# A change to a kernel

A Trainium2 kernel in raw Bass. Each change is traced through the code before it is run; then its result is given, and at the end why.

## The inputs

From the reference program:

~~~python
D_MODEL = 1024
BATCH = 1
SEQ = 512
DEPTH = 2
CONF_WIDTH = 512
CONF_KERNEL = 31
SC_WIDTH = 512
SC_KERNEL = 3
MLA_HEADS = 8
QK_NOPE = 64
QK_ROPE = 32
V_HEAD = 64
Q_LORA = 384
KV_LORA = 256
MLA_WIDTH = MLA_HEADS * V_HEAD
ROPE_THETA = 10000.0
Q_BLOCK = 128
N_BRANCH = 3
LN_EPS = 1e-5
RMS_EPS = 1e-6
DEEPNORM_ALPHA = (2 * DEPTH) ** 0.25
DEEPNORM_BETA = (8 * DEPTH) ** -0.25
ADA_SCALE = 0.5
IN_SIZES = (2 * CONF_WIDTH, CONF_WIDTH, 3 * SC_WIDTH, SC_WIDTH, Q_LORA, KV_LORA, QK_ROPE, MLA_WIDTH, N_BRANCH * D_MODEL)
D_IN = 2 * CONF_WIDTH + CONF_WIDTH + 3 * SC_WIDTH + SC_WIDTH + Q_LORA + KV_LORA + QK_ROPE + MLA_WIDTH + N_BRANCH * D_MODEL
CTX_LEN = 256
GRID_W = 64
N_MIXERS = 2
EXPAND = 2
D_INNER = EXPAND * D_MODEL
MLSTM_HEADS = 4
MLSTM_HEAD_DIM = D_INNER // MLSTM_HEADS
CHUNK = 64
CONV_K = 3
FOURIER_GROUPS = 8
FOURIER_GROUP_DIM = D_INNER // FOURIER_GROUPS
N_MLSTM_LAYERS = (DEPTH + 1) // 2
N_FOURIER_LAYERS = DEPTH // 2
EPS = 1e-6
H = MLSTM_HEADS
def setup_inputs(seed=0):
    out = dict(first_inputs(seed))
    for name, value in second_inputs(seed + 1).items():
        if name != "x":
            out[name + "_2"] = value
    return out
def setup_inputs(seed=0):
    import zlib
    import numpy as np
    out = dict(_drawn_inputs(seed))
    spreads = {}
    factors = {'b_ada': 8.0,
     'conv_a_w': 2.808,
     'conv_a_b': 8.0,
     'ln_a_g': 8.0,
     'ln_a_b': 8.0,
     'q_norm_g': 8.0,
     'kv_norm_g': 8.0,
     'w_uq': 8.0,
     'w_ukv': 4.372,
     'w_c_out': 4.558,
     'm_conv_b_2': 3.446,
     'm_b_i_2': 8.0}
    for name, (base, spread) in spreads.items():
        noise = np.random.default_rng([zlib.crc32(name.encode()), seed]).standard_normal(out[name].shape)
        drawn = base * np.exp(spread * noise) if base else spread * noise
        out[name] = __import__('jax').numpy.asarray(drawn.astype(out[name].dtype))
    for name, factor in factors.items():
        out[name] = (out[name] * factor).astype(out[name].dtype)
    return out
~~~

## The kernel

This version passes the check below. Parts that the changes do not touch are left out, as marked.

~~~python
from contextlib import ExitStack
import numpy as np
import concourse.bass as bass
from concourse import mybir
F32 = mybir.dt.float32
F32R = mybir.dt.float32r
I32 = mybir.dt.int32
ACT = mybir.ActivationFunctionType
ALU = mybir.AluOpType
AX = mybir.AxisListType.X
D = 1024
KT = D // 128
S = 512
L1 = 2
# ... lines 15 to 22 left out
SM_SCALE = (NOPE + ROPE) ** -0.5
# ... lines 24 to 37 left out
RING = 3
# ... lines 39 to 42 left out
PER_LAYER = 87
# ... lines 44 to 80 left out
def program(nc, io, known):
    ctx = ExitStack()
    with ctx:
        base = (nc.sbuf_base + 63) // 64 * 64
        names = [0]
        def at(offset, shape, dtype=F32):
# ... lines 87 to 91 left out
        R_H, R_U, R_W = 0, 16 * KB, 48 * KB
        R_ADA, R_L, R_B = 84 * KB, 92 * KB, 122 * KB
        R_T, R_Q, R_V, R_C = 138 * KB, 148 * KB, 180 * KB, 196 * KB
        T = 2 * KB
        x = at(R_H, [128, KT, S])
        uH, uL = at(R_U, [128, KT, S], F32R), at(R_U + 16 * KB, [128, KT, S], F32R)
# ... lines 98 to 114 left out
        q_lat, kv_lat = at(R_L, [128, 3, S]), at(R_L + 3 * T, [128, 2, S])
# ... lines 116 to 122 left out
        x_old = at(R_B, [128, KT, S])
        tmp = [at(R_T + T * i, [128, S]) for i in range(5)]
        b_pad = at(R_L + 9 * T, [128, TAPS_B - 1 + S])
        qf, kf = at(R_Q, [128, HEADS, S]), at(R_Q + 16 * KB, [128, HEADS, S])
        mH, mL = at(R_Q, [128, KT, S], F32R), at(R_Q + 16 * KB, [128, KT, S], F32R)
        sq_t = (tmp[0], tmp[1], tmp[4])
# ... lines 129 to 134 stand in the diff
        rope = at(R_C, [128, S])
        ident, mask, ones = (at(R_C + T + 512 * i, [128, 128]) for i in range(3))
        vec = at(R_C + 2 * T, [128, NVEC])
# ... lines 138 to 147 left out
        rs, eps_x, spare = at(o_small + 224, [128, 4]), at(o_small + 256, [128, 1]), at(o_small + 288, [128, 1])
# ... lines 149 to 156 left out
        banks = [ctx.enter_context(nc.psum_tensor(f"bank{i}", [128, 512], F32)) for i in range(8)]
        x_park = nc.dram_tensor("x_park", [KT, 128, S], F32, kind="Internal").ap()
        pe_done, act_done, dve_done = sem("pe_done"), sem("act_done"), sem("dve_done")
        weights_hi, weights_lo = sem("weights_hi"), sem("weights_lo")
        raw_landed = [sem(f"raw_landed{i}") for i in range(RING)]
        ada_landed = [sem(f"ada_landed{i}") for i in range(ADA_RING)]
        shift_landed, scale_landed = ([[sem(f"{n}_landed{g}{half}") for half in range(2)] for g in range(4)] for n in ("shift", "scale"))
# ... lines 164 to 240 left out
        for h in range(MH):
# ... lines 242 to 246 left out
            elif more:
# ... lines 248 to 263 left out
        def X_BANK(h, c): return (PAIR_A, PAIR_B, PAIR_C, PAIR_A)[c] if h == 0 else PAIR_B if (h, c) == (1, 1) else PAIR_C
        V_BANK = (6, 7, 2, 3, 6, 7)
        W_BANK = (0, 1, 6, 7)
# ... lines 267 to 272 stand in the diff
        P, A, Dn = cp.when, ca.when, cd.when
        def V(name, l=0, j=0, n=1):
            return vec[:, VEC[name, l] + j:VEC[name, l] + j + n]
        block = ctx.enter_context(nc.Block())
        def B_QL(l): return PER_LAYER * l
        def B_KVL(l): return PER_LAYER * l + 3
# ... lines 279 to 286 left out
        def B_O(l): return PER_LAYER * l + 79
# ... lines 288 to 309 left out
        def _(sp):
            def first_block(b):
                sp.dma_start(raw_of(b)[:], io["blocks"][b]).then_inc(own_landed if b in own_raw else raw_landed[b % RING], 16)
            def first_shift(g, half):
                tiles = io["w_ada"][8 * (g // 2) + 4 * half:8 * (g // 2) + 4 * half + 4].rearrange("t p c -> p t c")
                sp.dma_start(ada_first[g][SHIFT][half][:], tiles[:, :, W_ADA * (g % 2):W_ADA * (g % 2 + 1)]).then_inc(shift_landed[g][half], 16)
            def first_x(j):
                sp.dma_start(x[:, j, :], io["x"][j]).then_inc(x_landed[j], 16)
            def first_scale(g, half):
                tiles = io["w_ada"][16 + 8 * (g // 2) + 4 * half:16 + 8 * (g // 2) + 4 * half + 4].rearrange("t p c -> p t c")
                sp.dma_start(ada_first[g][SCALE][half][:], tiles[:, :, W_ADA * (g % 2):W_ADA * (g % 2 + 1)]).then_inc(scale_landed[g][half], 16)
# ... lines 321 to 377 left out
        def _(pool):
# ... lines 379 to 392 left out
            def key_rope_low(b):
                pool.wait_ge(weights_hi, b + 1)
                high, raw = (w[:].rearrange("p (t c) -> p t c", c=128) for w in (hi_of(b), raw_of(b)))
                for t in (0, KT // 2):
                    tiles = slice(t, t + KT // 2)
# ... lines 398 to 440 left out
        def _(act):
            split = [0]
            def split_to(n):
                while split[0] < min(n, NBLOCKS):
                    b = split[0]
                    if b in own_raw:
                        act.wait_ge(own_landed, 16)
                    elif b % RING == 0 and b:
                        act.wait_ge(raw_landed[0], 16 * (b // RING))
                    else:
                        act.wait_ge(raw_landed[b % RING], 16 * (b // RING + 1))
                    if b - RING in GATE_BLOCKS:
                        act.wait_ge(dve_done, Dn("gate_w", GATE_BLOCKS[b - RING]))
                    elif b >= 2 * RING:
                        act.wait_ge(pe_done, P("block", b - (2 * RING if b < 3 * RING else RING)))
                    if b in UKV_BLOCKS:
                        act.activation(w_hi[b % RING][:].rearrange("p (t h c) -> p t h c", t=2, h=HEADS),
                                       by_head(w_raw[b % RING]).rearrange("p h t c -> p t h c"), ACT.Copy).then_inc(weights_hi, 1)
                    else:
                        act.activation(hi_of(b)[:], raw_of(b)[:], ACT.Copy).then_inc(weights_hi, 1)
                    split[0] += 1
            def first_scale(half):
                tiles = io["w_ada"][16 + 4 * half:16 + 4 * half + 4].rearrange("t p c -> p t c")
                act.dma_start(ada_first[0][SCALE][half][:], tiles[:, :, 0:W_ADA]).then_inc(scale_landed[0][half], 16)
# ... lines 465 to 475 left out
            act.activation(c_t[:], c_in[:], ACT.Tanh, scale=0.5).then_inc(act_done, a("c_tanh"))
# ... lines 477 to 482 left out
            def root_ahead():
                act.activation(spare[:], eps_rms[:], ACT.Sqrt).then_inc(act_done, a())
            def layer_out(l, j):
                act.wait_ge(dve_done, Dn(l, "x_norm", j))
                act.activation(x[:, j, :], x[:, j, :], ACT.Identity, bias=V("ln_b", l, j)).then_inc(act_done, a(l, "y", j))
            def u_high(l, j):
# ... lines 489 to 491 left out
                act.activation(uH[:, j, :], tmp[U_TMP[j % 3]][:], ACT.Identity, bias=scale1[:, 1, j:j + 1]).then_inc(act_done, a(l, "uH", j))
            def norm_squares(tiles, js, cols, label, tmp=tmp, ready=None):
                for j in js:
# ... lines 495 to 499 left out
                    act.activation(tmp[j % n][:, 0:cols], tiles[:, j, :], ACT.Square).then_inc(act_done, a(*label, "sq", j))
            def summed_square(label, ring, j, ready):
# ... lines 502 to 505 left out
                act.activation(ring[j % n][:], x[:, j, :], ACT.Square).then_inc(act_done, a(*label, "sq", j))
            def norm_std(cols, n, label, tmp=tmp, bank=3):
# ... lines 508 to 510 left out
                act.activation(tmp[2][:, 0:cols], banks[bank][:, 0:cols], ACT.Sqrt, bias=eps_rms[:], scale=1.0 / (128 * n))\
                    .then_inc(act_done, a(*label, "std"))
            def norm_high(hi, j, cols, shift, label, tmp=tmp):
                act.wait_ge(dve_done, Dn(*label, "scaled", j))
                act.activation(hi[:, j, :], tmp[3 + j % 2][:, 0:cols], ACT.Identity, bias=shift).then_inc(act_done, a(*label, "uH", j))
            def x_source(l, i): return io["x"][i] if l == 0 else x_park[i]
# ... lines 517 to 525 stand in the diff
                    act.activation(dst, bank, func, **kw).then_inc(act_done, a(*label))
                    if step is not None:
                        split_to(step + 1 + RING)
                def square(dst, src, label, j, free):
                    if free is not None:
                        act.wait_ge(pe_done, P(*free))
# ... lines 532 to 549 stand in the diff
                    root_ahead()
                    split_to(2 * RING + 1)
# ... lines 552 to 558 stand in the diff
                for j in range(3):
# ... lines 560 to 565 stand in the diff
                act.activation(tmp[4][64:128, :], banks[7][0:64, :], ACT.Copy).then_inc(act_done, a(l, "k_rope_low"))
# ... lines 567 to 572 stand in the diff
                        for j in range(2):
                            act.wait_ge(dve_done, Dn(l, "kn", j))
                            act.activation(knH[:, j, :], kv_lat[:, j, :], ACT.Copy).then_inc(act_done, a(l, "knH", j))
                for h in range(HEADS):
# ... lines 577 to 579 left out
                    if h == 3:
                        split_to(B_UQ(l) + RING + 3)
                for t in range(4):
                    evac(v_tok[:, t, :], banks[KV_BANK[t % 2]][:], (l, "v", t), None)
                split_to(B_UKV(l) + 2 + RING)
                unit, scored = [0], [0]
                def exp_unit():
# ... lines 587 to 595 left out
                    act.activation(prob[:, u % 2, 0:n], banks[3 + u % 2][:, 0:n], ACT.Exp, bias=nb[:, u % 2:u % 2 + 1],
                                   scale=SM_SCALE, accum_out=rs[:, u % 4:u % 4 + 1]).then_inc(act_done, a(l, "exp", u))
                def scale_unit(u):
                    n = (UNITS[u][0] + 1) * 128
                    act.wait_ge(dve_done, Dn(l, "rsum", u))
                    act.activation(prob[:, u % 2, 0:n], prob[:, u % 2, 0:n], ACT.Copy, scale=ri[:, u % 2:u % 2 + 1]).then_inc(act_done, a(l, "scaled", u))
# ... lines 602 to 632 left out
                for j in range(NA):
                    def mid(j=j):
# ... lines 635 to 637 left out
                        act.activation(tmp[j % 2][:], banks[0][:], ACT.Tanh, scale=0.5).then_inc(act_done, a(l, "a2", j))
# ... lines 639 to 645 left out
                for j in range(NA):
                    for k, name in enumerate(("xb", "gc", "gb", "bg")):
                        def mid(j=j, k=k, name=name):
# ... lines 649 to 653 left out
                            if name == "bg":
# ... lines 655 to 658 left out
                                act.activation(tmp[0][:], banks[k % 2][:], ACT.Tanh, scale=0.5).then_inc(act_done, a(l, "bg", j))
# ... lines 660 to 663 left out
                for j in range(NA):
                    def mid(j=j):
# ... lines 666 to 670 left out
                        act.activation(tmp[0][:], banks[j % 2][:], ACT.Tanh, scale=0.5).then_inc(act_done, a(l, "ag", j))
                        split_to(B_AG(l) + j + 1 + RING)
                    units(24 + j, mid)
                for j in range(NA):
                    def mid(j=j):
                        act.wait_ge(pe_done, P(l, "cg", j))
                        act.wait_ge(dve_done, Dn(l, "csilu", j - 1) if j else Dn(l, "ag", NA - 1))
                        act.activation(tmp[0][:], banks[j % 2][:], ACT.Tanh, scale=0.5).then_inc(act_done, a(l, "cg", j))
# ... lines 679 to 683 left out
                def c_high(j):
# ... lines 685 to 687 left out
                    act.activation(cH[:, j, :], c_silu[:, j, :], ACT.Copy, scale=0.5).then_inc(act_done, a(l, "cH", j))
                def merge_gate(j, k):
# ... lines 690 to 693 left out
                    else:
                        act.wait_ge(dve_done, Dn(l, "mL", j - 2))
# ... lines 696 to 699 left out
                for j in range(NA):
                    act.wait_ge(dve_done, Dn(l, "a_cent", j))
                    act.activation(a_sq_t[j], a_acc[:, j, :], ACT.Square).then_inc(act_done, a(l, "a_sq", j))
                o_pair(15)
                act.wait_ge(pe_done, P(l, "a_sq", NA - 1))
                act.activation(tmp[2][:, 0:128], banks[3][:, 0:128], ACT.Sqrt, bias=eps_ln[:], scale=1.0 / WA).then_inc(act_done, a(l, "a_std"))
# ... lines 706 to 709 left out
                for j in range(NA):
# ... lines 711 to 716 left out
                    act.activation(tmp[j % 2][:], a_acc[:, j, :], ACT.Tanh, scale=0.5).then_inc(act_done, a(l, "a_tanh", j))
                merge_gate(0, 2)
                for j in range(NA):
                    act.wait_ge(dve_done, Dn(l, "a_out", j))
                    act.activation(aH[:, j, :], a_acc[:, j, :], ACT.Copy, scale=0.25).then_inc(act_done, a(l, "aH", j))
# ... lines 722 to 727 left out
                for q in range(4):
                    for n in range(6 if q else 0):
                        merge_gate(2 * q + n // 3, n % 3)
                        if l == L1 - 1 and q == 1:
# ... lines 732 to 734 left out
                    for n in range(6):
                        act.wait_ge(pe_done, P(l, "yb", 2 * q + n // 3, n % 3))
                        split_to(B_Y(l) + 9 * q + 6 + (n + 1) // 2 + RING)
                        if n >= 4:
                            c = n - 4
# ... lines 740 to 746 stand in the diff
                        act.wait_ge(pe_done, P(l, "yb", KT - 1, 2))
                        for i in range(KT // 2, KT):
                            act.dma_start(x_old[:, i, :], x_source(l, i)).then_inc(x_back, 16)
                    if l < L1 - 1:
                        continue
# ... lines 752 to 758 left out
                        norm_std(CTX, KT, ("nc",), ctx_tmp, 4)
                    if j in (5, 6):
# ... lines 761 to 767 stand in the diff
                        act.wait_ge(pe_done, P(l, "x_sq", j - 3))
                    act.activation(sq_t[j % 3][:], x[:, j, :], ACT.Square).then_inc(act_done, a(l, "x_sq", j))
                if l == L1 - 1:
                    for i in CONTEXT_PART[7]:
                        norm_high(cH2, i, CTX, ada[:, 3, i:i + 1], ("nc",), ctx_tmp)
                act.wait_ge(pe_done, P(l, "x_sq", KT - 1))
                act.activation(tmp[2][:, 0:128], banks[3][:, 0:128], ACT.Sqrt, bias=eps_x[:], scale=1.0 / D).then_inc(act_done, a(l, "x_std"))
            for j in range(KT):
                act.wait_ge(dve_done, Dn(L1 - 1, "x_norm", j))
                if j >= 3:
                    act.wait_ge(pe_done, P("n0", "sq", j - 3))
                act.activation(sq_t[j % 3][:], x[:, j, :], ACT.Square, bias=V("ln_b", L1 - 1, j)).then_inc(act_done, a("n0", "sq", j))
            norm_std(S, KT, ("n0",), bank=5)
            split_to(AB["gates", 0] + 1 + RING)
            for j in range(KT // 2):
                layer_out(L1 - 1, j)
            for j in range(KT):
                norm_high(uH, j, S, ada[:, 2, j:j + 1], ("n0",))
                if j + KT // 2 < KT:
                    layer_out(L1 - 1, j + KT // 2)
# ... lines 788 to 870 left out
            for h in range(MH):
# ... lines 872 to 906 left out
                for e in range(NC):
                    act.wait_ge(pe_done, P("k", h, e))
                    latents, context = KEY_BANK[e % 2]
                    act.activation(kH[:, e, CTX:], banks[latents][:], ACT.Copy, scale=DH ** -0.5).then_inc(act_done, a("kH", h, e))
                    act.activation(kH[:, e, 0:CTX], banks[context][:, 0:CTX], ACT.Copy, scale=DH ** -0.5).then_inc(act_done, a("kcH", h, e))
# ... lines 912 to 939 left out
                for i in range(4):
                    score_out(h, i)
                    if i == 0:
# ... lines 943 to 945 left out
                        act.activation(g_e[0:8, :], g_e[0:8, :], ACT.Ln, bias=ones[0:8, 0:1]).then_inc(act_done, a("g_ln"))
# ... lines 947 to 949 left out
            act.activation(m_cols[:, :, 2:4, :], m_cols[:, :, 2:4, :], ACT.Exp, scale=-1.0).then_inc(act_done, a("guard"))
# ... lines 951 to 955 left out
            for h in range(MH):
# ... lines 957 to 962 left out
                def weights_dir(i):
# ... lines 964 to 966 left out
                    for k in range(2):
                        bias = m_cols[:, i, k, 4 * k + h:4 * k + h + 1]
                        act.activation(w_dir[:, k, d0:d1], w_dir[:, k, d0:d1], ACT.Exp, bias=bias).then_inc(act_done, a())
# ... lines 970 to 1060 left out
            def fz_evac(g):
# ... lines 1062 to 1064 left out
                act.activation(f_b[:], banks[5][:, 0:HP], ACT.Copy, scale=V("not_first")).then_inc(act_done, a("f_b", g))
                if g + 1 == FG:
                    half_out()
                for c in range(2):
# ... lines 1069 to 1073 left out
                    act.activation(f_s[c][:], banks[c][:], ACT.Tanh, scale=0.5).then_inc(act_done, a("fz", g, c))
                    split_to(B_FZ(g) + c + 1 + RING)
            def fy_high(g):
                for c in range(2):
# ... lines 1078 to 1081 left out
                    act.activation(fyH[:, 2 * g + c, :], f_s[c][:], ACT.Copy, scale=0.5).then_inc(act_done, a("fyH", g, c))
            def half_out():
                act.wait_ge(dve_done, Dn("half_y"))
                act.activation(half_yH[:], half_t[:], ACT.Copy, scale=0.5).then_inc(act_done, a("half_yH"))
# ... lines 1086 to 1110 left out
        def _(dve):
            def wd(*label):
                dve.wait_ge(dve_done, Dn(*label) if label else cd.n)
            def wa(*label):
                dve.wait_ge(act_done, A(*label))
            def wp(*label):
                dve.wait_ge(pe_done, P(*label))
# ... lines 1118 to 1121 left out
            def low_of(scale, dst, src, hi, *label):
                dve.scalar_tensor_tensor(dst, src, scale, hi.bitcast(F32), ALU.mult, ALU.subtract).then_inc(dve_done, d(*label))
            dve.memset(ones[:], 1.0).then_inc(dve_done, d())
            dve.memset(eps_ln[:], LN_EPS).then_inc(dve_done, d())
            dve.memset(eps_x[:], LN_EPS / ALPHA ** 2).then_inc(dve_done, d())
# ... lines 1127 to 1138 left out
            def ada_folded(row, bias, first, n, slot):
                for m in range(4):
                    part, at = slice(32 * m, 32 * (m + 1)), 16 * slot
                    dve.tensor_tensor(ada[part, row, first:first + n], banks[7][part, at + m:at + 4 * n:4],
                                      V("b_ada", bias, first, n)[part, :], ALU.add).then_inc(dve_done, d())
# ... lines 1144 to 1197 left out
            def first_out(g):
# ... lines 1199 to 1201 left out
                shift, scale = (banks[7][:, at:at + 64:32] for at in (128, 192))
                dve.tensor_tensor(ada[:, 0, 2 * g:2 * g + 2], shift, V("b_ada", 0, 2 * g, 2), ALU.add).then_inc(dve_done, d())
                dve.tensor_tensor(scale1[:, 0, 2 * g:2 * g + 2], scale, scale1[:, 1, 2 * g:2 * g + 2], ALU.add).then_inc(dve_done, d("first_out", g))
# ... lines 1205 to 1229 left out
            def norm_recip(cols, label, tmp=tmp):
                wa(*label, "std")
                if cols == S:
                    dve.reciprocal(tmp[2][:, 0:S // 4], tmp[2][:, 0:S // 4]).then_inc(dve_done, d(*label, "rstd"))
                    wp(*label, "spread")
                    return
                dve.reciprocal(tmp[2][:, 0:cols], tmp[2][:, 0:cols]).then_inc(dve_done, d())
                wd()
            def norm_parts(tiles, hi, lo, js, cols, shift, label, tmp=tmp, ready=None, rstd=None):
                def low_part(j):
                    wa(*label, "uH", j)
                    dve.scalar_tensor_tensor(lo[:, j, :], tmp[3 + j % 2][:, 0:cols], shift(j), hi[:, j, :].bitcast(F32),
                                             ALU.add, ALU.subtract).then_inc(dve_done, d(*label, "uL", j))
                for j in js:
                    if j >= 2:
                        wd(*label, "uL", j - 2)
                    if ready:
                        wa(*ready(j))
                    dve.scalar_tensor_tensor(tmp[3 + j % 2][:, 0:cols], tiles[:, j, :], scale1[:, 1, j:j + 1],
                                             rstd[:] if rstd else tmp[2][:, 0:cols], ALU.mult, ALU.mult).then_inc(dve_done, d(*label, "scaled", j))
                    if j > js[0]:
                        low_part(j - 1)
# ... lines 1252 to 1257 stand in the diff
                gate = ada[:, l, 2 * KT:3 * KT]
                wd()
                dve.tensor_scalar(gate, gate, 1.0 / ALPHA, None, ALU.mult).then_inc(dve_done, d())
# ... lines 1261 to 1279 left out
            def spread_gates(h):
                b = AB["gates", h]
                dve.wait_ge(weights_lo, b + 1)
                if h >= 2:
                    wp("gate_k", h - 2, NC - 1)
# ... lines 1285 to 1292 left out
            for l in range(L1):
                if l == 0:
# ... lines 1295 to 1299 left out
                    fold_table()
                    scaled_vectors()
                    wa("rope_sin")
# ... lines 1303 to 1308 stand in the diff
                            .then_inc(dve_done, d(l, "u", j))
                    if j:
# ... lines 1311 to 1316 stand in the diff
                products(B_QL(l) + 3)
                wa(l, "q_std")
                dve.reciprocal(tmp[2][:, 0:128], tmp[2][:, 0:128]).then_inc(dve_done, d(l, "q", "rstd"))
                wp(l, "q", "spread")
                for j in range(3):
                    dve.scalar_tensor_tensor(q_lat[:, j, :], q_lat[:, j, :], V("q_norm_g", l, j), banks[2][:],
                                             ALU.mult, ALU.mult).then_inc(dve_done, d(l, "qn", j))
                for j in range(3):
                    wa(l, "qnH", j)
                    low(qnL[:, j, :], q_lat[:, j, :], qnH[:, j, :], l, "qnL", j)
# ... lines 1327 to 1340 left out
                dve.reciprocal(tmp[0][:], tmp[0][:]).then_inc(dve_done, d())
# ... lines 1342 to 1380 left out
                def row_recip(u):
# ... lines 1382 to 1384 left out
                    dve.reciprocal(ri[:, u % 2:u % 2 + 1], rs[:, u % 4:u % 4 + 1]).then_inc(dve_done, d(l, "rsum", u))
# ... lines 1386 to 1473 left out
                dve.reciprocal(tmp[2][:, 0:128], tmp[2][:, 0:128]).then_inc(dve_done, d(l, "a", "rstd"))
# ... lines 1475 to 1488 left out
                for j in range(KT):
# ... lines 1490 to 1498 left out
                    for jj in (j - 1, j):
                        c = 3 * (jj % 2)
                        for k in range(3):
# ... lines 1502 to 1504 left out
                            wp(l, "yb", jj, k)
# ... lines 1506 to 1516 left out
                if l + 1 < L1:
                    gate_over_alpha(0)
# ... lines 1519 to 1532 stand in the diff
                        norm_scales(3, 0)
                        norm_recip(CTX, ("nc",), ctx_tmp)
                    if l == L1 - 1 and j == 1:
# ... lines 1536 to 1541 stand in the diff
                        .then_inc(dve_done, d(l, "x_cent", j))
                if l == L1 - 1:
                    context_parts(CONTEXT_PART[7])
                wa(l, "x_std")
                dve.reciprocal(tmp[2][:, 0:128], tmp[2][:, 0:128]).then_inc(dve_done, d(l, "x", "rstd"))
                if l == L1 - 1:
                    frames()
                wp(l, "x", "spread")
            for j in range(KT):
                x_norm(L1 - 1, j)
# ... lines 1552 to 1554 left out
            norm_parts(x, uH, uL, range(KT), S, lambda j: ada[:, 2, j:j + 1], ("n0",), ready=lambda j: (L1 - 1, "y", j), rstd=banks[5])
            def conv(h, c, first=0, last=12):
                w = lambda k: V("m_conv_w", 0, 9 * (NC * h + c) + k)
                bias = V("m_conv_b", 0, NC * h + c)
# ... lines 1559 to 1572 left out
                for out, src, k in order[first:last]:
                    if out is line and k == 3 or out is grid and k == 0:
                        dve.tensor_scalar(out, src, w(k), bias, ALU.mult, ALU.add).then_inc(dve_done, d())
# ... lines 1576 to 1688 left out
            def weigh(h, i):
# ... lines 1690 to 1705 left out
                dve.reciprocal(den[:, 0:2], den[:, 0:2]).then_inc(dve_done, d())
# ... lines 1707 to 1877 left out
        def _(pe):
# ... lines 1879 to 1885 left out
            def chunk(out, tiles, label, ends=(), middle=None):
                for n, (b, s, xh, xl) in enumerate(tiles):
                    if n == len(tiles) // 2 and middle:
                        middle()
                    if n == 0 or b != tiles[n - 1][0]:
                        pe.wait_ge(weights_lo, b + 1)
                    wh, wl = w_at(b, s)
                    mm = product(out, wh, wl, xh, xl, n == 0, n == len(tiles) - 1)
                    if b in ends and n + 1 < len(tiles) and tiles[n + 1][0] != b:
                        mm.then_inc(pe_done, p("block", b))
                mm.then_inc(pe_done, p(*label))
                if tiles[-1][0] in ends:
                    cp.also("block", tiles[-1][0])
                for b in ends:
                    if b in [PER_LAYER * l + ADA_FOLD for l in range(L1)]:
                        fold_quarters(b // PER_LAYER)
            def u_chunk(bank, b, label, middle=None):
                chunk(bank[:], [(b, k, uH[:, k, :], uL[:, k, :]) for k in range(KT)], label, (b,), middle)
# ... lines 1904 to 1914 left out
            def first_chunks(out, b, labels, ready, xh=uH, xl=uL):
                for k in range(KT):
                    pe.wait_ge(dve_done, ready(k))
                    for n, bank in enumerate(out):
                        if k == 0:
                            pe.wait_ge(weights_lo, b + n + 1)
                        wh, wl = w_at(b + n, k)
                        mm = product(bank[:], wh, wl, xh[:, k, :], xl[:, k, :], k == 0, k == KT - 1)
                        if k == KT - 1:
                            mm.then_inc(pe_done, p(*labels[n]))
                            cp.also("block", b + n)
            def first_four(banks, labels):
                def step(k, n):
                    pe.wait_ge(dve_done, Dn(0, "uL", k))
# ... lines 1929 to 1959 left out
            def sum_rows(bank, tile, n, j, label):
                pe.matmul(bank[:], ones[:], tile, start=(j == 0), stop=(j == n - 1)).then_inc(pe_done, p(*label))
            def sum_quarters(bank, tile, first, last, label):
                for j in range(4):
                    mm = pe.matmul(bank[32 * j:32 * j + 32, 0:128], ones[:, 0:32], tile[:, 128 * j:128 * (j + 1)], start=first, stop=last)
                mm.then_inc(pe_done, p(*label))
            def spread(bank, quarters, label):
                pe.wait_ge(dve_done, Dn(*label, "rstd"))
# ... lines 1968 to 1971 left out
                mm.then_inc(pe_done, p(*label, "spread"))
# ... lines 1973 to 1975 left out
            def context_tile(c, middle=None):
                b = AB["x", 0, c]
                pe.wait_ge(dve_done, Dn("nc", "uL", KT - 1))
# ... lines 1979 to 2018 left out
            for l in range(L1):
                if l:
                    keep_busy(5, 1)
                    spread(banks[6], tmp[2], (l - 1, "x"))
# ... lines 2023 to 2030 stand in the diff
                    u_chunk(banks[6], B_KVL(l) + 1, (l, "kv_lat", 1))
                for j in range(3):
                    pe.wait_ge(act_done, A(l, "q_lat_sq", j))
                    sum_quarters(banks[2], tmp[U_TMP[j]], j == 0, j == 2, (l, "q_sq", j))
                if l:
                    u_chunk(banks[6], B_KVL(l) + 1, (l, "kv_lat", 1), turn)
                key_rope_chunk(l, None if l else turn)
                pe.wait_ge(act_done, A(l, "q_std"))
                for j in range(2):
                    pe.wait_ge(act_done, A(l, "kv_lat_sq", j))
                    if j == 0:
                        pe.wait_ge(dve_done, Dn(l, "qn", 2))
                    sum_rows(banks[2], tmp[j % 2][:], 2, j, (l, "kv_sq", j))
# ... lines 2044 to 2049 left out
                for h in range(1, HEADS):
# ... lines 2051 to 2053 left out
                    tiles = [(B_UQ(l) + (3 * h + k) // 8, (3 * h + k) % 8, qnH[:, k, :], qnL[:, k, :]) for k in range(3)]
                    ends = [B_UQ(l) + i for i in range(3) if 3 * h <= 8 * i + 7 < 3 * h + 3]
                    chunk(banks[Q_BANK[h % 4]][:], tiles, (l, "q", h), ends)
# ... lines 2057 to 2172 left out
                for j in range(NA):
# ... lines 2174 to 2176 left out
                    sum_quarters(banks[3], a_sq_t[j], j == 0, j == NA - 1, (l, "a_sq", j))
                merge(0, 1, lambda: spread(banks[3], tmp[2], (l, "a")))
                for q in range(4):
# ... lines 2180 to 2183 left out
                    for c in range(2):
                        jj = 2 * q + c
                        for k in range(3):
# ... lines 2187 to 2193 left out
                            if n >= 5:
                                pe.wait_ge(dve_done, Dn(l, "gy", *divmod(n - 5, 3)))
                            b, half = B_Y(l) + 9 * q + 6 + (3 * c + k) // 2, (3 * c + k) % 2
# ... lines 2197 to 2209 stand in the diff
                sum_rows(banks[6], x[:, KT - 1, :], 2, 1, (l, "x_mean"))
                for j in range(KT):
                    pe.wait_ge(act_done, A(l, "x_sq", j))
                    sum_quarters(banks[3], sq_t[j % 3], j == 0, j == KT - 1, (l, "x_sq", j))
            def pair(b, slots, lat, con, bank_pair, label, free, end, middle=None):
# ... lines 2215 to 2218 left out
                for n, s in enumerate(slots):
                    if n == len(slots) // 2 and middle:
                        middle()
# ... lines 2222 to 2237 left out
            def start_gates():
                pe.wait_ge(dve_done, Dn("gate_zero"))
                pe.wait_ge(dve_done, Dn(L1 - 1, "x_norm", KT - 1))
# ... lines 2241 to 2288 left out
            for k in range(KT):
                pe.wait_ge(dve_done, Dn("n0", "uL", k))
# ... lines 2291 to 2605 left out
def second_blocks(g):
# ... lines 2607 to 2625 left out
    wo = tiles_of(g["m_w_out_2"][0])
# ... lines 2627 to 2678 left out
def kernel(**inputs):
# ... lines 2680 to 2682 left out
    def build(known):
        nc = bacc.Bacc("TRN2", target_bir_lowering=False, num_devices=1)
        io = {n: nc.dram_tensor(n, a.shape, mybir.dt.from_np(a.dtype), kind="ExternalInput").ap() for n, a in arrays.items()}
        io["out"] = nc.dram_tensor("out", (KT, 128, S), F32, kind="ExternalOutput").ap()
# ... lines 2687 to 2691 left out
~~~

## The check

Each version is built for the chip and then run in the instruction-level simulator with its race detector on. The run must end, and the outputs must be finite and agree with the reference within bounds. A version can fail by a data race, a semaphore race, a deadlock, NaN or inf, wrong values, a read of memory that it has not written, or a refusal by the build. The simulator fills memory that was never written with NaN and refuses most reads of bytes that still belong to an earlier tile.

## Change 1, to the kernel above

~~~diff
--- before.py
+++ after.py
@@ -129,6 +129,7 @@
         v_tok = at(R_V, [128, 4, HEADS * VH])
         prob, prob_t = at(R_V + 8 * KB, [128, 2, S]), at(R_V + 12 * KB, [128, 2, S])
         cH, cL = at(R_V, [128, NA, S], F32R), at(R_V + 8 * KB, [128, NA, S], F32R)
+        x_sq_t = (tmp[0][:], tmp[1][:], tmp[4][:], tmp[2][:], prob[:, 0, :], prob[:, 1, :])
         a_sq_t = (tmp[0][:], tmp[1][:], tmp[2][:], prob[:, 0, :])
         c_silu = at(R_L + 9 * T, [128, NA, S])
         a_gate, o_t = at(R_H, [128, NA, S]), at(R_H + 8 * KB, [128, NA, S])
@@ -267,6 +268,8 @@
         GQ, GK = 0, NC
         GATE_BLOCKS = {AB["gates", h]: h for h in range(MH)}
         OUT_BANK = (7, 2)
+        OFFSET = {4: (0, 1, 5), 5: (2, 3, 6), 6: (7,)}
+        SQUARES = (4, 0, 1, 5, 2, 3, 6, 7)
         CONTEXT_PART = {5: range(4), 6: range(4, 6), 7: range(6, KT)}
         cp, ca, cd = (Count(known and known[i]) for i in range(3))
         p, a, d = cp.mark, ca.mark, cd.mark
@@ -517,9 +520,9 @@
             for l in range(L1):
                 for j in range(KT if l else 0):
                     u_high(l, j)
-                def park_layer(l):
+                def park_layer(l, js):
                     act.wait_ge(act_done, A(l, "y", KT - 1))
-                    for j in range(KT):
+                    for j in js:
                         act.dma_start(x_park[j], x[:, j, :]).then_inc(x_parked, 16)
                 def evac(dst, bank, label, step, func=ACT.Copy, **kw):
                     act.wait_ge(pe_done, P(*label))
@@ -532,18 +535,14 @@
                     act.wait_ge(act_done, A(l, label, j))
                     act.activation(dst, src, ACT.Square).then_inc(act_done, a(l, label + "_sq", j))
                 for j in range(3):
-                    made_ahead = l and j == 1
-                    evac(q_lat[:, j, :], banks[(0, 1, 4)[j]][:], (l, "q_lat", j), B_QL(l) + j if l and j != 1 else None)
-                    if made_ahead:
-                        for i in range(KT):
-                            layer_out(l - 1, i)
-                        split_to(B_QL(l) + j + 1 + RING)
+                    evac(q_lat[:, j, :], banks[(0, 1, 4)[j]][:], (l, "q_lat", j), None)
                 if l == 0:
                     evac(kv_lat[:, 0, :], banks[3][:], (l, "kv_lat", 0), None)
                 for j in range(3):
                     square(tmp[U_TMP[j]][:], q_lat[:, j, :], "q_lat", j, None)
                 if l:
-                    evac(kv_lat[:, 0, :], banks[3][:], (l, "kv_lat", 0), B_KVL(l))
+                    split_to(B_QL(l) + 2 + RING)
+                    evac(kv_lat[:, 0, :], banks[3][:], (l, "kv_lat", 0), None)
                 else:
                     act.wait_ge(dve_done, Dn("rope_angle"))
                     act.activation(rope[64:128, :], tmp[4][64:128, :], ACT.Sin).then_inc(act_done, a("rope_sin"))
@@ -552,7 +551,9 @@
                 act.wait_ge(pe_done, P(l, "q_sq", 2))
                 act.activation(tmp[2][:, 0:128], banks[2][:, 0:128], ACT.Sqrt, bias=eps_rms[:], scale=1.0 / QL).then_inc(act_done, a(l, "q_std"))
                 if l:
-                    park_layer(l - 1)
+                    split_to(B_KVL(l) + 1 + RING)
+                    for i in range(KT):
+                        layer_out(l - 1, i)
                 evac(kv_lat[:, 1, :], banks[6][:], (l, "kv_lat", 1), None)
                 for j in range(2):
                     square(tmp[j % 2][:], kv_lat[:, j, :], "kv_lat", j, None)
@@ -560,6 +561,8 @@
                     act.wait_ge(dve_done, Dn(l, "qn", j))
                     act.activation(qnH[:, j, :], q_lat[:, j, :], ACT.Copy).then_inc(act_done, a(l, "qnH", j))
                 split_to(B_KVL(l) + 2 + RING)
+                if l:
+                    park_layer(l - 1, range(3))
                 act.wait_ge(pe_done, P(l, "kv_sq", 1))
                 act.activation(tmp[0][:], banks[2][:], ACT.Sqrt, bias=eps_rms[:], scale=1.0 / KVL).then_inc(act_done, a(l, "kv_std"))
                 act.wait_ge(pe_done, P(l, "k_rope"))
@@ -567,6 +570,8 @@
                 split_to(B_KR(l) + 1 + RING)
                 for h in range(HEADS):
                     evac(qf[0:NOPE, h, :], banks[Q_BANK[h % 4]][0:NOPE, :], (l, "q", h), None)
+                    if l and h < KT - 3:
+                        park_layer(l - 1, (3 + h,))
                     if h in (2, 4):
                         split_to(B_UQ(l) + RING + h // 2)
                     if h == 3:
@@ -740,7 +745,20 @@
                             j = 2 * q + c
                             act.wait_ge(dve_done, Dn(l, "m", j))
                             act.activation(mH[:, j, :], sig[3 * c][:], ACT.Copy, scale=0.5).then_inc(act_done, a(l, "mH", j))
+                def x_squares(ns):
+                    for n in ns:
+                        j = SQUARES[n]
+                        act.wait_ge(dve_done, Dn(l, "r" if j >= KT // 2 else "x_off", j))
+                        if n >= 6:
+                            act.wait_ge(pe_done, P(l, "x_sq", n - 6))
+                        act.activation(x_sq_t[n % 6], x[:, j, :], ACT.Square).then_inc(act_done, a(l, "x_sq", n))
                 for j in range(KT):
+                    if l < L1 - 1 and j in (5, 6):
+                        x_squares(range(3 * j - 15, 3 * j - 12))
+                    if l < L1 - 1 and j == KT - 1:
+                        root_ahead()
+                        x_squares((6, 7))
+                        continue
                     act.wait_ge(pe_done, P(l, "wo", j))
                     split_to(B_O(l) + j + 1 + RING)
                     if j == 0:
@@ -761,7 +779,11 @@
                         for i in CONTEXT_PART[j]:
                             norm_high(cH2, i, CTX, ada[:, 3, i:i + 1], ("nc",), ctx_tmp)
                 if l < L1 - 1:
-                    root_ahead()
+                    act.wait_ge(dve_done, Dn(l, "x_var"))
+                    act.activation(tmp[2][:, 0:128], tmp[2][:, 0:128], ACT.Sqrt, bias=eps_x[:], scale=1.0 / D).then_inc(act_done, a(l, "x_std"))
+                    act.wait_ge(pe_done, P(l, "wo", KT - 1))
+                    split_to(B_O(l) + KT + RING)
+                    continue
                 for j in range(KT):
                     act.wait_ge(dve_done, Dn(l, "x_cent", j))
                     if j >= 3:
@@ -1252,6 +1274,8 @@
                 low_part(js[-1])
             def x_norm(l, j):
                 dve.scalar_tensor_tensor(x[:, j, :], x[:, j, :], V("ln_g", l, j), banks[6][:], ALU.mult, ALU.mult).then_inc(dve_done, d(l, "x_norm", j))
+            def x_cent(l, j):
+                dve.scalar_tensor_tensor(x[:, j, :], banks[7][:], -1.0 / D, x[:, j, :], ALU.mult, ALU.add).then_inc(dve_done, d(l, "x_cent", j))
             def context_parts(js):
                 norm_parts(ctx_x, cH2, cL2, js, CTX, lambda i: ada[:, 3, i:i + 1], ("nc",), ctx_tmp)
             def gate_over_alpha(l):
@@ -1303,6 +1327,7 @@
                     dve.tensor_scalar(rope[64:128, :], rope[64:128, :], r_sign, None, ALU.mult).then_inc(dve_done, d("rope"))
                 for j in range(KT + 1 if l else 0):
                     if j < KT:
+                        wd(l - 1, "x_cent", j)
                         if j >= 3:
                             wd(l, "uL", j - 3)
                         dve.scalar_tensor_tensor(tmp[U_TMP[j % 3]][:], x[:, j, :], scale1[:, 0, j:j + 1], banks[6][:], ALU.mult, ALU.mult)\
@@ -1311,6 +1336,8 @@
                         wa(l, "uH", j - 1)
                         dve.scalar_tensor_tensor(uL[:, j - 1, :], tmp[U_TMP[(j - 1) % 3]][:], scale1[:, 1, j - 1:j], uH[:, j - 1, :].bitcast(F32),
                                                  ALU.add, ALU.subtract).then_inc(dve_done, d(l, "uL", j - 1))
+                    if 0 < j < KT - 1:
+                        x_cent(l - 1, j + 1)
                 for j in range(KT if l else 0):
                     x_norm(l - 1, j)
                 products(B_QL(l) + 1)
@@ -1519,14 +1546,28 @@
                     gate_over_alpha(l + 1)
                     input_scales(l + 1)
                 dve.wait_ge(x_front_back, 16 * (KT // 2) * (l + 1))
+                def offset(tiles, j):
+                    wd()
+                    dve.scalar_tensor_tensor(tiles[:, j, :], banks[6][:], -2.0 / D, tiles[:, j, :], ALU.mult, ALU.add).then_inc(dve_done, d(l, "x_off", j))
                 for j in range(KT):
                     if j == KT // 2:
                         dve.wait_ge(x_back, 16 * (KT // 2) * (l + 1))
+                        if l < L1 - 1:
+                            wp(l, "x_pivot")
+                            offset(x_old, j)
                     wp(l, "wo", j)
                     held = x if j < KT // 2 else x_old
+                    if l < L1 - 1 and j >= KT // 2:
+                        wd(l, "x_off", j)
                     dve.scalar_tensor_tensor(x[:, j, :], banks[j % 2][:], ada[:, l, 2 * KT + j:2 * KT + j + 1], held[:, j, :], ALU.mult, ALU.add)\
                         .then_inc(dve_done, d(l, "r", j))
-                    if 0 < j < KT - 1:
+                    if l < L1 - 1:
+                        if j % 4 and j < KT - 1:
+                            wd()
+                            dve.tensor_tensor(tmp[3][:], x[:, j - 1, :] if j % 4 == 1 else tmp[3][:], x[:, j, :], ALU.add).then_inc(dve_done, d(l, "r_sum", j))
+                        for i in OFFSET.get(j, ()):
+                            offset(x if i < KT // 2 else x_old, i)
+                    elif 0 < j < KT - 1:
                         wd()
                         dve.tensor_tensor(tmp[3][:], x[:, 0, :] if j == 1 else tmp[3][:], x[:, j, :], ALU.add).then_inc(dve_done, d(l, "r_sum", j))
                     if l == L1 - 1 and j == 4:
@@ -1536,6 +1577,21 @@
                         clear_gates()
                     if l == L1 - 1 and j in (5, 6):
                         context_parts(CONTEXT_PART[j])
+                if l < L1 - 1:
+                    wp(l, "x_off_sum")
+                    dve.tensor_scalar(tmp[2][:, 0:128], banks[4][:, 0:128], -1.0 / D, None, ALU.mult).then_inc(dve_done, d())
+                    wd()
+                    dve.tensor_tensor(tmp[2][:, 0:128], tmp[2][:, 0:128], banks[4][:, 0:128], ALU.mult).then_inc(dve_done, d())
+                    wp(l, "x_sq", KT - 1)
+                    wd()
+                    dve.tensor_tensor(tmp[2][:, 0:128], tmp[2][:, 0:128], banks[3][:, 0:128], ALU.add).then_inc(dve_done, d(l, "x_var"))
+                    wa(l, "x_std")
+                    dve.reciprocal(tmp[2][:, 0:128], tmp[2][:, 0:128]).then_inc(dve_done, d(l, "x", "rstd"))
+                    wp(l, "x_mean")
+                    x_cent(l, 0)
+                    x_cent(l, 1)
+                    wp(l, "x", "spread")
+                    continue
                 wp(l, "x_mean")
                 for j in range(KT):
                     dve.scalar_tensor_tensor(x[:, j, :], banks[6][:], -1.0 / D, x[:, j, :], ALU.mult, ALU.add)\
@@ -2023,8 +2079,7 @@
                     keep_busy(5, 2)
                 turn = lambda: spread(banks[2], tmp[2], (l, "q"))
                 if l:
-                    first_chunks(banks[0:2], B_QL(l), [(l, "q_lat", j) for j in range(2)], lambda k: Dn(l, "uL", k))
-                    u_chunk(banks[4], B_QL(l) + 2, (l, "q_lat", 2))
+                    first_chunks((banks[0], banks[1], banks[4]), B_QL(l), [(l, "q_lat", j) for j in range(3)], lambda k: Dn(l, "uL", k))
                     u_chunk(banks[3], B_KVL(l), (l, "kv_lat", 0))
                 else:
                     first_four([banks[0], banks[1], banks[4], banks[3]], [*((l, "q_lat", j) for j in range(3)), (l, "kv_lat", 0)])
@@ -2197,13 +2252,33 @@
                             xh, xl = ((aH, aL), (bH, bL), (cH, cL))[k]
                             chunk(banks[2 + n % 5][:], [(b, 4 * half + i, xh[:, i, :], xl[:, i, :]) for i in range(NA)],
                                   (l, "yb", jj, k), (b,) if half else ())
+                def pivot_sum(l):
+                    pe.wait_ge(dve_done, Dn(l, "r_sum", KT // 2 - 1))
+                    sum_rows(banks[6], tmp[3][:], 1, 0, (l, "x_pivot"))
+                def x_square_sums(ns):
+                    for n in ns:
+                        pe.wait_ge(act_done, A(l, "x_sq", n))
+                        sum_quarters(banks[3], x_sq_t[n % 6], n == 0, n == KT - 1, (l, "x_sq", n))
                 pe.wait_ge(act_done, A(l, "mg", KT - 1, 2))
                 first_chunks(banks[0:2], B_O(l), [(l, "wo", j) for j in range(2)], lambda k: Dn(l, "mL", k), mH, mL)
                 for j in range(2, KT):
                     pe.wait_ge(dve_done, Dn(l, "r", j - 2))
-                    chunk(banks[j % 2][:], [(B_O(l) + j, k, mH[:, k, :], mL[:, k, :]) for k in range(KT)], (l, "wo", j), (B_O(l) + j,))
+                    middle = None
+                    if l < L1 - 1:
+                        middle = {4: lambda: pivot_sum(l), KT - 1: lambda: x_square_sums(range(6))}.get(j)
+                    chunk(banks[j % 2][:], [(B_O(l) + j, k, mH[:, k, :], mL[:, k, :]) for k in range(KT)], (l, "wo", j), (B_O(l) + j,), middle)
                     if l == L1 - 1 and 2 <= j <= 4:
                         norm_sums(range(3 * j - 6, min(3 * j - 3, KT)), CTX, ("nc",), ctx_tmp, 4)
+                if l < L1 - 1:
+                    pe.wait_ge(dve_done, Dn(l, "r_sum", KT - 2))
+                    sum_quarters(banks[4], tmp[3], True, False, (l, "x_off_first"))
+                    x_square_sums((6,))
+                    pe.wait_ge(dve_done, Dn(l, "r", KT - 1))
+                    sum_quarters(banks[4], x[:, KT - 1, :], False, True, (l, "x_off_sum"))
+                    x_square_sums((KT - 1,))
+                    sum_rows(banks[7], tmp[3][:], 2, 0, (l, "x_mean_first"))
+                    sum_rows(banks[7], x[:, KT - 1, :], 2, 1, (l, "x_mean"))
+                    continue
                 pe.wait_ge(dve_done, Dn(l, "r_sum", KT - 2))
                 sum_rows(banks[6], tmp[3][:], 2, 0, (l, "x_mean_first"))
                 pe.wait_ge(dve_done, Dn(l, "r", KT - 1))
~~~

### Trace

1. Hunks in order.
- New `x_sq_t`: six views over tmp[0], tmp[1], tmp[4], tmp[2] and two rows of `prob`.
- New tables `OFFSET` and `SQUARES`.
- `park_layer(l, js)` now parks a subset.
- Layer 1 start on ACT: `layer_out` moves from after `q_lat` 1 to after `q_std`. Splits move, and parking is spread over later points.
- Layer 0 end on ACT: squares are taken early and Sqrt is fed by `x_var`.
- DVE: `x_cent` reads bank 7, offsets read bank 6, variance is built in tmp[2], and centring is spread into layer 1.
- PE: `first_chunks` takes three banks; new pivot, square and offset sums go to banks 6, 3, 4 and 7.

2. Algebra. With L1 = 2, only l = 0 takes the new tail. `r_sum` at j = 1, 2, 3 gives x0+..+x3, and `pivot_sum` sums 512 channels into bank 6. `-2.0 / D` is -1/512, so each offset subtracts the mean of that half. Tiles 0..3 are offset in x; 4..7 are offset in `x_old` before `r`. The shifted first half then sums to zero, so tmp[3] (x4+x5+x6) plus x7 is the whole sum. Variance as sum of squares minus sum²/D, with Sqrt scale 1/D, is correct. Each variance instruction has at most one PSUM tensor input, as the Trainium skill's PSUM page demands.

3. Does tmp[3] get overwritten while PE reads it for the pivot? DVE does `wp(l, "x_pivot")` at j = 4 and overwrites tmp[3] at j = 5. That line orders them.

4. `x_squares` runs n = 0..2 at ACT j = 5 (tiles 4, 0, 1), n = 3..5 at j = 6 (tiles 5, 2, 3), and n = 6, 7 at the end. Is there a cycle with PE's middle at wo 7? Tiles 0..5 need only r 4, r 5 and the offsets through j = 5. The split at j = 4 reaches block B_O+7, so wo 5, 6 and 7 already have high halves requested. ACT issues n = 5 before waiting for wo 6. No cycle appears. The delayed split after `x_std` waits on wo 7, which does not depend on it.

5. Ring reuse: n = 6 writes tmp[0] after P(x_sq, 0), and n = 7 writes tmp[1] after P(x_sq, 1). tmp[2] holds n = 3; DVE writes it after `wp(l, "x_off_sum")`, which PE issues after sums 0..6. The Trainium skill's TensorE page states that matmuls complete in program order, so that read has ended. `prob` overlaps cL, but squares 4 and 5 follow `x_off`, hence wo, which PE runs after the yb chunks that read cL.

6. Accumulation: bank 4 receives start at `x_off_first` and stop at `x_off_sum`; bank 3 runs n = 0..7; bank 7 is a two-matmul group. Each open group has its own bank or, in banks 3 and 4, its own quadrant, so no start flag clears another group's bits.

7. Layer 1 centring: x_cent 0 and 1 come before the loop, and iteration j makes x_cent j+1 for j = 1..6. `wd(l - 1, "x_cent", j)` guards u. The last bank 7 read, x_cent 7, precedes uL 7, which PE awaits before the key-rope chunk. Bank 7 is ordered.

8. Bank 6 in layer 1 holds the spread rstd. After the u loop DVE runs `x_norm(l - 1, j)` for eight tiles, each reading `banks[6][:]`. PE later writes bank 6 with `u_chunk(banks[6], B_KVL(l) + 1, (l, "kv_lat", 1), turn)`. What orders that write after x_norm 7?

9. Before the change ACT ran `layer_out` for all i after evacuating `q_lat` 1. That includes `act.wait_ge(dve_done, Dn(l, "x_norm", j))`. Only then came `q_lat` 2 and the squares. PE's `pe.wait_ge(act_done, A(l, "q_lat_sq", j))` therefore carried x_norm 7.

10. Now ACT goes through three evacs, three squares, split and kv_lat 0, then `q_std`, and only then `layer_out`. So `q_lat_sq` no longer implies x_norm. PE's waits in layer 1 before kv_lat 1 are `spread`'s on (l - 1, "x", "rstd") and uL 0..7 (all before x_norm on DVE), `weights_lo`, and `q_lat_sq`. None of the visible waits names x_norm or a later DVE mark.

11. Does `turn` close it? It waits on (l,"q","rstd"), which is after x_norm on DVE. But `chunk` calls `middle()` at n = 4 of 8; tiles 0..3 have already written bank 6, the first with start. It comes too late for them.

12. Does `weights_lo` close it? `split_to(B_QL(l) + 2 + RING)` makes high halves through B_QL+4 = B_KVL+1, before `layer_out`. Whoever makes the low halves is mostly left out; `key_rope_low` on Pool shows one that waits on `weights_hi`. If DVE made block B_KVL+1 after x_norm, an order would exist; the printed lines do not show it. `fold_quarters` may wait on DVE after some block, but ADA_FOLD's value is left out.

13. Timing often hides this: x_norm is eight 512-column operations, while PE runs the kv_lat 0 chunk and the square sums. Yet that is no ordering, and the Trainium skill's PSUM page calls for a semaphore guard by bank and quadrant between two engines.

14. Parking: j = 0..2 and then 3 + h for h = 0..4 covers all eight tiles, after `layer_out`. The total x_parked count is unchanged. The guards on reusing R_H are left out.

15. Weighing. The arithmetic, rings, banks 3, 4 and 7, and the wait graph hold. The one open access is PE's start of kv_lat 1 in bank 6 against DVE's x_norm reads, whose only visible order left with the moved `layer_out`. The forecast is a data race there, with doubt left by the unseen producer of `weights_lo`.

Verdict before the run: it fails with a data race (chance of passing: 35 in 100).

### Result

The version failed with a data race.

~~~text
PsumBankConflict: PSUM bank conflict (core 0): PE WRITE(bank6) and the earlier DVE READ(bank6) both use PSUM bank 6, partitions 0-31, and nothing orders them: the earlier instruction is DVE instruction #648 and engine PE is only synchronized with DVE instructions through #640.
Prior Instruction I-6543 : DVE TensorScalarPtr out=[dt.float32@t1_0_49_set+3584:[[4096, 128], [1, 512]]] in=[dt.float32@t1_0_49_set+3584:[[4096, 128], [1, 512]], dt.float32@t89_204800_137_set+184:[[657, 128], [1, 1]], dt.float32@bank6_set:[[512, 128], [1, 512]]] op0=AluOpType.mult reverse0=False op1=AluOpType.mult reverse1=False apply_transpose=False is_tensor_scalar_addr=False is_scalar_tensor_tensor=True is_tensor_tensor_scan=False negate_second_output=False  update:S[dve_done]++1
Current Instruction I-12967 :  PE Matmult wait:S[weights_lo]>=92 out=[dt.float32@bank6_set:[[512, 128], [1, 512]]] in=[dt.float32r@t2_16384_50_set:[[4096, 128], [1, 512]], dt.float32r@t8_65536_56_set:[[1024, 128], [1, 128]]] start_tensor_calc=True stop_tensor_calc=False tile_size=(128, 128) tile_position=(0, 0) 
~~~

## Trying a fix

Steps 8 to 12 found it. DVE #648 reads `x` at +3584, tile 7 of 512 columns, so it is `x_norm` 7; PE is synchronized only through #640. The matmul waiting for `weights_lo` 92 starts block 87 + 3 + 1 = 91, `kv_lat` 1, in bank 6.

~~~diff
--- before.py
+++ after.py
@@ -2089,4 +2089,5 @@
                     sum_quarters(banks[2], tmp[U_TMP[j]], j == 0, j == 2, (l, "q_sq", j))
                 if l:
+                    pe.wait_ge(dve_done, Dn(l - 1, "x_norm", KT - 1))
                     u_chunk(banks[6], B_KVL(l) + 1, (l, "kv_lat", 1), turn)
                 key_rope_chunk(l, None if l else turn)
~~~

The added wait puts all eight `x_norm` reads before the first matmul of `kv_lat` 1 into bank 6. It adds no cycle: DVE reaches `x_norm` 7 after `uL` 7 without needing `q_sq` or `kv_lat` 1, and no semaphore count changes. The moved `layer_out` stays where the change put it. The main risk is a later fault hidden by this one, most likely in the delayed parking and the left-out guards on reuse of `R_H`. Chance of passing: 84 in 100.

The patched version passed the check.

The run confirms that ordering `kv_lat` 1 in bank 6 after `x_norm` 7 cures the race, and that nothing it hid fails this check; the patched version was not run on a chip. The patch keeps the moved `layer_out` and gives up the overlap of that chunk's first half with the `x_norm` operations. The forecast's risk about parking rested on left-out guards; the check passed.

## Why change 1 failed

The deciding rule is the PSUM page's: guard PSUM by bank × quadrant with a semaphore. Before the change, the early `layer_out` carried that order to PE through `q_lat_sq`.

By that page, a TensorE write meeting a VectorE read there raises `PSUM_COLLISION`, and the read mostly gets wrong data. A run on hardware would go wrong then, and also when the write lands before an `x_norm` read; how often was not measured.

The trace in hindsight. The forecast before the first run was right. Steps 8 to 11 decided it: they name the reader, the writer, the lost `q_lat_sq` path and the late `turn`.

The recount agrees: `split_to` up to 87 + 2 + 3 = 92 makes blocks through 91; parking is 3 + 5 = 8 tiles; `-2.0 / D` is -1/512.

Step 12 left open whether `weights_lo` brings the order, since its producer and `ADA_FOLD` are left out. The result settles that doubt: the matmul's own wait on it brings no order with the `x_norm` reads. Step 14 left the reuse guards on `R_H` unseen; the patched version passed the check with the parking as the change placed it. The trace named no second fault, and none showed.

To carry over. When a change moves an engine's work later, list which waits of other engines were carried transitively by its old place. Then check each PSUM rewrite against the last access, read or write, of every other engine to the same bank and quadrants, at the chunk's first matmul and not its middle.
